# A change to a kernel

A Trainium2 kernel in raw Bass. Each change is traced through the code before it is run; then its result is given, and at the end why.

## The inputs

From the reference program:

~~~python
D_MODEL = 1024
BATCH = 1
SEQ = 256
DEPTH = 2
DEC_BATCH = 8
DEC_SEQ = 8
PAST_LEN = 1024
PAGE_SIZE = 128
N_MIXERS = 2
N_LAYERS_A = (DEPTH + 1) // 2
N_LAYERS_B = DEPTH // 2
H_A = 8
HD_A = 64
A_IN = 2 * H_A * HD_A + 2 * H_A * HD_A + H_A * 2 * HD_A
H_B = 16
KV_B = 4
HD_B = 64
H_I = 8
D_I = 64
IDX_ROT = D_I // 2
TOPK_MAX = 256
B_IN = H_B * HD_B + 2 * KV_B * HD_B + H_I * D_I + D_I + H_I
ROPE_THETA = 500000.0
ROT_FRAC = 4
N_EXPERTS = 16
N_GROUPS = 4
E_PER_GROUP = N_EXPERTS // N_GROUPS
TOP_K = 2
D_FF = 512
P_DIM = 256
ALPHA = (2 * DEPTH) ** 0.25
BETA = (8 * DEPTH) ** -0.25
LN_EPS = 1e-5
RMS_EPS = 1e-5
Q_BLOCK = 128
kernel_name = 'hybrid_diffattn_dsa_moe_step'
F32 = jnp.float32
~~~

The reference program's inputs, by name, type and shape:

~~~text
x_prompt: float32 [1, 256, 1024]
x_sample: float32 [8, 8, 1024]
cache_a_k: float32 [1, 80, 128, 16, 64]
cache_a_v: float32 [1, 80, 128, 8, 128]
cache_b_k: float32 [1, 80, 128, 4, 64]
cache_b_v: float32 [1, 80, 128, 4, 64]
cache_b_kidx: float32 [1, 80, 128, 64]
page_table: int32 [8, 8]
p_prompt: float32 [2, 1, 256, 256]
p_sample: float32 [2, 8, 8, 256]
a_w_in: float32 [1, 1024, 3072]
a_w_out: float32 [1, 1024, 1024]
a_lam_q1: float32 [1, 64]
a_lam_k1: float32 [1, 64]
a_lam_q2: float32 [1, 64]
a_lam_k2: float32 [1, 64]
a_subln: float32 [1, 128]
b_w_in: float32 [1, 1024, 2120]
b_w_out: float32 [1, 1024, 1024]
ln_g: float32 [2, 2, 1024]
ln_b: float32 [2, 2, 1024]
router_w: float32 [1024, 16]
router_b: float32 [16]
moe_w_gate: float32 [2, 16, 1024, 512]
moe_w_up: float32 [2, 16, 1024, 512]
moe_w_down: float32 [2, 16, 512, 1024]
ple_proj: float32 [2, 256, 1024]
ple_gate_w: float32 [2, 1024, 1024]
ple_gate_b: float32 [2, 1024]
~~~

## The kernel

This version passes the check below. Parts that the changes do not touch are left out, as marked.

~~~python
from contextlib import ExitStack
import numpy as np
import concourse.bass as bass
from concourse import mybir
F32 = mybir.dt.float32
I32 = mybir.dt.int32
U32 = mybir.dt.uint32
ALU = mybir.AluOpType
ACT = mybir.ActivationFunctionType
AX = mybir.AxisListType
D = 1024
P = 128
KD = D // P
SEQ = 256
DB, DQ = 8, 8
NS = DB * DQ
TOK = SEQ + NS
TILES = ((0, 128), (128, 128), (256, NS))
PAGE = 128
NPAGE = 8
PAST = PAGE * NPAGE
NK = PAST + NS
HA, HB, KVB, HI, HD = 8, 16, 4, 8, 64
NE, NG, EG, FF, PD = 16, 4, 4, 512, 256
FK = FF // P
A_IN = 3 * D
B_IN = HB * HD + 2 * KVB * HD + HI * HD + HD + HI
OFF_K, OFF_V, OFF_QI, OFF_KI, OFF_WI = 1024, 1280, 1536, 2048, 2112
SEL_PROMPT, SEL_SAMPLE = 64, 256
# ... lines 30 to 32 left out
IDX_SCALE = (HI ** -0.5) * (HD ** -0.5)
LAM_INIT = 0.2
OUT_GAIN = 1.0 - LAM_INIT
BIG = 1e30
# ... lines 37 to 42 stand in the diff
def const_layout():
    at, out = 0, {}
    for name, n in (("ident", 128), ("causal", 2 * 256), ("newmask", DB * NS), ("fold", 128), ("c0", 1), ("c1", 1),
                    ("eps", 1), ("cosA", 3 * 8), ("sinA", 3 * 8), ("cosI", 3 * 16), ("sinI", 3 * 16),
# ... lines 47 to 66 left out
    for row in range(P):
# ... lines 68 to 76 left out
    for name, half in (("A", 8), ("I", 16)):
# ... lines 78 to 118 left out
        self.items, self.landed, self.used, self.total = {}, [], [], [0] * SLOTS
    def add(self, name, used, dmas=1):
# ... lines 121 to 152 left out
def build(nc, x_prompt, x_sample, cache_a_k, cache_a_v, cache_b_k, cache_b_v, cache_b_kidx, page_table,
# ... lines 154 to 156 left out
    stream = plan()
    pool_pages = cache_a_k.shape[1]
    with ExitStack() as ctx:
        def sb(name, shape, dt=F32):
            return ctx.enter_context(nc.sbuf_tensor(name, shape, dt))
        sems = {}
        def S(name):
            base = stage_of(name)[0]
            if base not in sems:
                sems[base] = ctx.enter_context(nc.semaphore(base))
            return sems[base]
        def at(name, value):
            base, layer = stage_of(name)
            return S(name), value + (PER_LAYER[base] if layer else 0)
        ring = sb("ring", [P, SLOTS, 4096])
        X = sb("X", [P, 3, D])
        XT = sb("XT", [P, KD, TOK])
        QKV = sb("QKV", [P, 3, A_IN])
        KT = sb("KT", [P, KD, TOK])
        QB = sb("QB", [P, 2048])
        PR = sb("PR", [P, NK])
        KP = sb("KP", [P, 2048])
        OR = sb("OR", [P, 2048])
        SM = sb("SM", [P, 2, 512])
# ... lines 181 to 183 left out
        G = sb("G", [P, 14, 48])
        small = sb("small", [P, 152])
        pt_sb = sb("pt_sb", [1, DB * NPAGE], page_table.dtype)
        PS = ctx.enter_context(nc.psum_tensor("PS", [P, 8, 512], F32))
        PSF = PS[:, :, :].rearrange("p b n -> p (b n)")
        def cst(name, rows=P):
            a, n = CONST[name]
            return C[0:rows, a:a + n]
        ident = cst("ident")
        causal = cst("causal").rearrange("p (t k) -> p t k", t=2)
# ... lines 194 to 200 left out
        ATP = G[:, :, :].rearrange("p m n -> p (m n)")[:, 0:512].rearrange("p (c n) -> p c n", c=2)
        QZI = KP[:, 0:1024].rearrange("p (u c q) -> p u c q", u=2, c=2)
# ... lines 203 to 208 stand in the diff
        QIB = QB[:, 1024:1536].rearrange("p (u r) -> p u r", u=4)
        WS = QB[:, 1536:1792].rearrange("p (u r) -> p u r", u=4)
        QCUR = SM[:, :, 0:256].rearrange("p u (h r) -> p u h r", h=HA)
        FOLD = SM[:, :, 256:384]
        SMF = SM[:, :, :].rearrange("p u n -> p (u n)")
        OB = SMF.rearrange("p (b u d) -> p b u d", b=DB, u=2)
        SELB = OR[:, 0:NK]
        HALF = 512 + NS
        PICK, SORTED = PR[:, 0:HALF], PR[:, HALF:HALF + SEL_SAMPLE]
        TURNED_SORTED = PR[:, HALF + SEL_SAMPLE:HALF + 2 * SEL_SAMPLE].rearrange("p (c r) -> p c r", c=2)
        SCORE, ABOVE, EQUAL = (QKV[:, t, B_IN:B_IN + HALF] for t in range(3))
        LEAST, TIES = small[:, 148:149], small[:, 149:150]
        PB = OR[:, NK:NK + 512].rearrange("p (t k) -> p t k", t=2)
        lamt = OR[:, 0:256].rearrange("p (m d) -> p m d", m=4)
        NMAX, SUMS, RC = small[:, 8:16], small[:, 16:24], small[:, 24:32]
        SUBLN, SGN, NLAM = small[:, 0:1], small[:, 1:2], small[:, 2:3]
        RMS = small[:, 32:64]
        STATS = small[:, 64:100].rearrange("p (t n) -> p t n", t=3)
# ... lines 227 to 233 stand in the diff
        MSG = QF[:, 4096:5120].rearrange("p (u n) -> p u n", u=2)
        MH = QF[:, 5120:6144].rearrange("p (u n) -> p u n", u=2)
# ... lines 236 to 243 left out
        places = nc.dram_tensor("places", [NE * 128, D], F32).ap()
# ... lines 245 to 248 left out
        landed = [S(f"ring_landed{s}") for s in range(SLOTS)]
# ... lines 250 to 254 left out
        def item(name):
            n = stream.items[name]
            return n, n % SLOTS
        def token_rows(prompt, sample, t):
            t0, n = TILES[t]
# ... lines 260 to 262 left out
        def _(sp):
            def place(name):
                n, s = item(name)
                if n >= SLOTS:
                    sp.wait_ge(*at(stream.used[n - SLOTS][0], stream.used[n - SLOTS][1]))
                return s
            def columns(name, w, c0, c1, rows_together):
# ... lines 270 to 272 left out
                sp.dma_start(ring[:, s, 0:KD * (c1 - c0)].rearrange("p (k n) -> p k n", k=KD),
                             view[:, :, c0:c1]).then_inc(landed[s], 16)
# ... lines 275 to 282 left out
            def pages(b, par, first):
                for j in range(NPAGE):
# ... lines 285 to 293 left out
                    elif j == 0:
                        sp.wait_ge(*at("pv_mm", b - 1))
# ... lines 296 to 303 left out
            sp.wait_ge(*at("kt_page_mm", 16 * DB))
            for j in range(2):
                columns(("a_out", j), a_w_out[0], 512 * j, 512 * j + 512, False)
            sp.wait_ge(*at("pv_mm", DB))
            for layer in range(2):
                n0 = stream.items[("moe", layer, 0, 0)]
                def expert(e, j, wait):
# ... lines 311 to 313 left out
                    sp.dma_start(ring[:, s, :], w[layer, bass.ds(e, 1)].rearrange("a (p k) n -> (a p) (k n)", p=P))\
                      .then_inc(landed[s], 16)
                for j in range(6):
                    n = n0 + j - SLOTS
                    before = layer == 0 and n < 6
                    expert(j // 3, j, (lambda: None) if before else
                           (lambda n=n: sp.wait_ge(*at(stream.used[n][0], stream.used[n][1]))))
# ... lines 321 to 424 left out
        def _(pe):
            pe.wait_ge(*at("ident_landed", 16))
            def transposed(layer, stage, view, ready, tiles=(0, 1, 2), banks=(0, 1, 2, 3)):
                first = TURNED[layer][stage]
                for u in range(2 * len(tiles)):
                    t, half = tiles[u // 2], u % 2
                    n = TILES[t][1]
                    if half == 0:
                        ready(t)
                    if u >= len(banks):
                        pe.wait_ge(*at(f"turn{layer}_evac", first + u - len(banks) + 1))
                    for j in range(4):
                        ins = pe.transpose(PS[:, banks[u % len(banks)], j * 128:j * 128 + n], view(t, 4 * half + j)[0:n],
                                           ident[0:n, 0:n])
                    ins.then_inc(S(f"turn{layer}_mm"), 1)
# ... lines 440 to 462 left out
            def prompt_stages(layer, m):
                v0 = (2 * D + m * 128 if layer == 0 else OFF_V + (m // 2) * 64)
                w, heads = (128, 1) if layer == 0 else (64, 2)
                def query():
                    if layer == 0:
                        pe.wait_ge(*at("qchunk", m + 1))
                    for t in range(2):
                        q = PSM[0][:, t, :] if layer == 0 else QKV[:, t, m * 128:m * 128 + 128]
                        ins = pe.transpose(PS[:, 7, 128 * t:128 * t + 128], q, ident)
                    ins.then_inc(S(f"pq{layer}_mm"), 1)
                def scores(qt):
                    if qt == 0:
                        pe.wait_ge(*at(f"pq{layer}_evac", m + 1))
                    else:
                        pe.wait_ge(*at(f"pmask{layer}", m * 2 + 1))
                    kw = 128 * (qt + 1)
                    for c in range(2):
                        kt = KTF[:, bass.ds(m * TOK, kw)] if layer == 0 else KT[:, m // 2, 0:kw]
                        ins = pe.matmul(PS[:, 7, c * 256:c * 256 + kw], QZ[:, c, 128 * qt:128 * qt + 128], kt,
                                        start=True, stop=True)
                    ins.then_inc(S(f"ps{layer}_mm"), 1)
                def turn(qt):
                    if qt == 0:
                        pe.wait_ge(*at(f"pmask{layer}", m * 2 + 2))
                    else:
                        pe.wait_ge(*at(f"po{layer}", m * 2 + 1))
                    pe.wait_ge(*at(f"pw{layer}", m * 2 + (qt + 1)))
                    for c in range(heads):
                        for kt in range(qt + 1):
                            ins = pe.transpose(PS[:, 7, (2 * c + kt) * 128:(2 * c + kt + 1) * 128],
                                               PSM[qt][:, c, kt * 128:kt * 128 + 128], ident)
                    ins.then_inc(S(f"pat{layer}_mm"), 1)
                def values(qt):
                    pe.wait_ge(*at(f"pat{layer}_evac", m * 2 + (qt + 1)))
                    for c in range(heads):
                        for kt in range(qt + 1):
                            ins = pe.matmul(PS[:, 7, c * w:c * w + w], ATP[:, c, kt * 128:kt * 128 + 128],
                                            QKV[:, kt, bass.ds(v0, w)], start=(kt == 0), stop=(kt == qt))
                    ins.then_inc(S(f"po{layer}_mm"), 1)
                return (query, lambda: scores(0), lambda: scores(1), lambda: turn(0), lambda: values(0),
                        lambda: turn(1), lambda: values(1))
            transposed(0, "tokens", lambda t, k: stream_chunk(X, t, k), lambda t: pe.wait_ge(*at(f"x_landed{t}", 16)))
# ... lines 505 to 508 left out
            pe.wait_ge(*at("turn0_evac", TURNED[0]["keys"] + 6))
# ... lines 510 to 522 left out
            def page_scores(b, par, j):
# ... lines 524 to 533 left out
                ins.then_inc(S("score_mm"), 1)
            def batch_a(b, par, i):
# ... lines 536 to 543 left out
                pe.wait_ge(*at("o_evac", b + 1))
# ... lines 545 to 549 left out
                ins.then_inc(S("score_mm"), 1)
                pe.wait_ge(*at("po0", b * 2 + 2))
                pe.wait_ge(*at("fold_ready", b + 1))
                for u in range(3):
                    for j in range(4 * u, min(4 * u + 4, 9)):
                        keys = min(128, NK - 128 * j)
                        c0 = (j % 4) * 128
# ... lines 557 to 560 left out
                for j in range(NPAGE + 1):
                    keys = min(128, NK - 128 * j)
# ... lines 563 to 569 left out
                ins.then_inc(S("pv_mm"), 1)
            pe.sem_inc(S("score_mm"), 1)
            with pe.Fori(0, DB // 2) as i:
                batch_a(i * 2, 0, i)
# ... lines 574 to 582 stand in the diff
                ins.then_inc(S("so_t0_mm"), 1)
            pe.wait_ge(*at("turn0_evac", TURNED[0]["outputs"] + 4))
            pe.wait_ge(*at("so_t0_evac", 8))
# ... lines 586 to 625 left out
            def experts_sparse(layer):
                n0 = stream.items[("moe", layer, 0, 0)]
                def slot_of(i, j):
                    s = (n0 + j) % SLOTS
                    pe.wait_ge(landed[s], i * 16 + stream.landed[n0 + j])
# ... lines 631 to 642 left out
                def expert(i, par, e, m):
                    p1 = 0 if m == 128 else 64
                    pe.wait_ge(*at(f"xe_evac{layer}", e + 1))
                    if m == 128:
                        rows(par, 64, 4).then_inc(S(f"second_mm{layer}"), 1)
# ... lines 648 to 660 left out
                    rows(1 - par, 0, 4).then_inc(S(f"rows_mm{layer}"), 1)
# ... lines 662 to 740 left out
            def gated_input(layer):
                n, s = item(("ple_p", layer))
                wp = ring[:, s, 0:2048].rearrange("p (k n) -> p k n", k=2)
                pe.wait_ge(landed[s], stream.landed[n])
# ... lines 745 to 754 left out
                for u in range(6):
                    j, t = u // 3, u % 3
                    t0, rows = TILES[t]
                    if t == 0:
                        ng, sg = item(("ple_g", layer, j))
                        pe.wait_ge(landed[sg], stream.landed[ng])
# ... lines 761 to 772 left out
            transposed(1, "tokens", lambda t, k: stream_chunk(X, t, k), lambda t: pe.wait_ge(*at("gated0", 4 + t)))
            pe.wait_ge(*at("turn1_evac", 6))
            project("qkv_mm1", [("b_in", j) for j in range(5)], [512] * 4 + [B_IN - 2048], "qkv_evac1")
            pe.wait_ge(*at("qkv_evac1", 15))
# ... lines 777 to 796 left out
            for m in range(2):
                query_chunk("pi", m, OFF_QI + m * 128)
            for u in range(8):
                m, qt = u // 2, u % 2
                if qt == 0:
# ... lines 802 to 810 stand in the diff
            pe.wait_ge(*at("pi_relu", 8))
            n, s = item("kidx")
            pe.wait_ge(landed[s], stream.landed[n])
            kx = ring[:, s, :].rearrange("p (r j e) -> p r j e", r=4, j=NPAGE)
# ... lines 815 to 853 left out
            pe.wait_ge(*at("sorted", SEL_SAMPLE // 8))
            for c in range(2):
                ins = pe.transpose(PS[:, 4, 128 * c:128 * c + 128], SORTED[:, 128 * c:128 * c + 128], ident)
            ins.then_inc(S("sort_mm"), 1)
            pe.wait_ge(*at("sort_evac", 1))
            for c in range(2):
# ... lines 860 to 897 stand in the diff
                    pe.matmul(PS[64 * c:64 * c + 64, 6, 0:NS], QBB[:, b, c, :], KT[:, 5 + c, 0:NS], start=True, stop=False)
                for c in range(2):
# ... lines 900 to 915 stand in the diff
                    keys = min(128, NK - 128 * j)
                    if j % 4 == 0:
                        pe.wait_ge(*at("bat_evac", b * 3 + (j // 4 + 1)))
                    for c in range(2):
                        v = vb[:, bb, j, c * 128:c * 128 + 128] if j < NPAGE else \
                            QKV[0:NS, 2, OFF_V + c * 128:OFF_V + c * 128 + 128]
# ... lines 922 to 927 stand in the diff
            transposed(1, "outputs", lambda t, k: QKV[:, t, 128 * k:128 * k + 128], lambda t: None, (0, 1))
            pe.wait_ge(*at("ob", 4 * DB))
            for u in range(2):
                for j in range(4):
                    ins = pe.transpose(PS[:, 4 + u, j * 128:j * 128 + 128],
                                       SMF[:, (4 * u + j) * 128:(4 * u + j + 1) * 128], ident)
                ins.then_inc(S("so_t1_mm"), 1)
            pe.wait_ge(*at("turn1_evac", TURNED[1]["outputs"] + 4))
# ... lines 936 to 942 left out
        def _(act):
            def copy(dst, src, sem=None, scale=None):
                ins = act.activation(dst, src, ACT.Copy) if scale is None else \
                    act.activation(dst, src, ACT.Copy, scale=scale)
                if sem is not None:
                    ins.then_inc(S(sem), 1)
            def copy_transposed(layer, stage, dst, tiles=(0, 1, 2), scale=None, banks=(0, 1, 2, 3)):
                first = TURNED[layer][stage]
                for u in range(2 * len(tiles)):
                    t, half = tiles[u // 2], u % 2
                    t0, n = TILES[t]
# ... lines 954 to 974 left out
            def prompt_stages(layer, m):
                def query():
                    act.wait_ge(*at(f"pq{layer}_mm", m + 1))
                    for c in range(2):
                        copy(QZ[64 * c:64 * c + 64, c, :], PS[64 * c:64 * c + 64, 7, 0:256],
                             f"pq{layer}_evac" if c else None)
                def exponentials(qt):
                    act.wait_ge(*at(f"pmax{layer}", m * 2 + (qt + 1)))
                    for c in range(2):
                        x, col = PSM[qt][:, c, :], 4 + 2 * qt + c
                        ins = act.activation(x, x, ACT.Exp, bias=NMAX[:, col:col + 1], accum_out=SUMS[:, col:col + 1])
                    ins.then_inc(S(f"pexp{layer}"), 1)
                def turned(qt):
                    act.wait_ge(*at(f"pat{layer}_mm", m * 2 + (qt + 1)))
                    kw = 128 * (qt + 1)
                    if layer == 0:
                        copy(ATP[:, 0, 0:kw], PS[:, 7, 0:kw], "pat0_evac")
                    else:
                        copy(ATP[:, :, 0:kw], PS[:, 7, :].rearrange("p (c k) -> p c k", c=2)[:, :, 0:kw], "pat1_evac")
                return query, exponentials, turned
# ... lines 995 to 997 left out
            act.wait_ge(*at("sums", 1))
            act.activation(small[:, 4:6], small[:, 6:8], ACT.Exp).then_inc(S("exp_or_root"), 1)
            def batch_a(b, par):
                query, exponentials, turned = prompt_stages(0, b)
                stages = {0: query, 2: lambda: exponentials(0), 3: lambda: (turned(0), exponentials(1)),
                          5: lambda: turned(1)}
                for j in range(NPAGE):
                    act.wait_ge(*at("kt_page_mm", b * 16 + (2 * j + 1)))
                    act.wait_ge(*at("score_mm", b * 9 + (max(j - 1, 0) + 1)))
# ... lines 1007 to 1012 left out
                for u in range(3):
                    act.wait_ge(*at("at_mm", b * 3 + (u + 1)))
                    keys, m = (128, 4) if u < 2 else (NS, 1)
# ... lines 1016 to 1019 left out
            act.sem_inc(S("kt_evac_act"), 2)
            act.sem_inc(S("exp_done"), 1)
# ... lines 1022 to 1028 stand in the diff
            for u in range(4):
                act.wait_ge(*at("so_t0_mm", u + 1))
                for hp in range(2):
                    src = PS[:, 4 + u, :].rearrange("p (b c t r) -> p b c t r", b=2, c=2, t=4)[:, :, hp, :, 8 * hp:8 * hp + 8]
# ... lines 1033 to 1039 left out
            def experts(layer):
# ... lines 1041 to 1044 left out
                act.activation(G[0:NS, 0, 32:48], PS[0:NS, 4, 32:48], ACT.Sigmoid).then_inc(S(f"aff{layer}"), 1)
# ... lines 1046 to 1139 left out
            copy(WS, PS[:, 7, 0:4 * NS].rearrange("p (u n) -> p u n", u=4), "bt_evac_act")
            for m in range(2):
                copy_query_chunk("pi", m)
            for u in range(8):
# ... lines 1144 to 1150 stand in the diff
                for half in range(2):
                    act.wait_ge(*at("kidx_mm", 2 * r + half + 1))
# ... lines 1153 to 1157 left out
            act.activation(RELU_NEW, PS[:, 7, 0:4 * NS], ACT.Relu).then_inc(S("si_relu"), 1)
# ... lines 1159 to 1165 left out
                if h % 2 == 0 and h < 6:
                    copy_index_keys(h // 2 + 1)
# ... lines 1168 to 1186 stand in the diff
                               accum_out=SUMS[:, b % 2:b % 2 + 1]).then_inc(S("expb_done"), 1)
                for u in range(3):
# ... lines 1189 to 1196 stand in the diff
                for hp in range(2):
                    src = PS[64 * hp:64 * hp + 64, 4 + u, :].rearrange("p (b h c q) -> p b h c q", b=4, h=8, c=2)[:, :, :, hp, :]
                    for bb in range(4):
# ... lines 1200 to 1207 left out
        def _(ve):
            chain = {"name": "vector_chain", "n": 0, "i": None, "per": 0}
            def link(ins):
                chain["n"] += 1
                ins.then_inc(S(chain["name"]), 1)
                ve.wait_ge(*at(chain["name"], chain["n"] if chain["i"] is None else
                               chain["i"] * chain["per"] + chain["n"]))
# ... lines 1215 to 1220 left out
            def rotate(t, c0, heads, half, cos, sin, tag):
                n = TILES[t][1]
                rot = 2 * half
                x = QKV[0:n, t, c0:c0 + heads * HD].rearrange("p (h d) -> p h d", h=heads)
                x4 = x[:, :, 0:rot].rearrange("p h (u f) -> p h u f", u=2)
                cs = cst(cos)[0:n, t * half:(t + 1) * half].unsqueeze(1).unsqueeze(1).to_broadcast([n, heads, 2, half])
                sn = cst(sin)[0:n, t * half:(t + 1) * half].unsqueeze(1).to_broadcast([n, heads, half])
                t1 = PR[0:n, 0:heads * rot].rearrange("p (h u f) -> p h u f", h=heads, u=2)
                t2 = PR[0:n, 512:512 + heads * rot].rearrange("p (h u f) -> p h u f", h=heads, u=2)
                ve.tensor_tensor(t2[:, :, 0, :], x4[:, :, 1, :], sn, ALU.mult)
                ve.tensor_tensor(t2[:, :, 1, :], x4[:, :, 0, :], sn, ALU.mult)
                link(ve.tensor_tensor(t1, x4, cs, ALU.mult))
                ve.tensor_tensor(x4[:, :, 0, :], t1[:, :, 0, :], t2[:, :, 0, :], ALU.subtract)
                ins = ve.tensor_tensor(x4[:, :, 1, :], t1[:, :, 1, :], t2[:, :, 1, :], ALU.add)
                if tag:
                    ins.then_inc(S(tag), 1)
                else:
                    link(ins)
            def prompt_stages(layer, m):
                def scores(qt):
                    kw = 128 * (qt + 1)
                    ve.wait_ge(*at(f"ps{layer}_mm", m * 2 + (qt + 1)))
                    s3 = PS[:, 7, :].rearrange("p (c k) -> p c k", c=2)[:, :, 0:kw]
                    bias = (causal if layer == 0 else PB)[:, qt, 0:kw].unsqueeze(1).to_broadcast([P, 2, kw])
                    ve.scalar_tensor_tensor(PSM[qt], s3, SCALE, bias, ALU.mult, ALU.add).then_inc(S(f"pmask{layer}"), 1)
                    ve.wait_ge(*at(f"pmask{layer}", m * 2 + (qt + 1)))
                    ve.tensor_reduce(NMAX[:, 4 + 2 * qt:6 + 2 * qt], PSM[qt], AX.X, ALU.max, negate=True)\
                      .then_inc(S(f"pmax{layer}"), 1)
                def weights(qt):
                    ve.wait_ge(*at(f"pexp{layer}", m * 2 + (qt + 1)))
                    rc = RC[:, 4 + 2 * qt:6 + 2 * qt]
                    link(ve.reciprocal(rc, SUMS[:, 4 + 2 * qt:6 + 2 * qt]))
                    p0, p1 = PSM[qt][:, 0, :], PSM[qt][:, 1, :]
                    if layer == 0:
                        link(ve.tensor_tensor(rc[:, 1:2], rc[:, 1:2], NLAM, ALU.mult))
                        link(ve.tensor_scalar(p0, p0, rc[:, 0:1], None, ALU.mult))
                        ve.scalar_tensor_tensor(p0, p1, rc[:, 1:2], p0, ALU.mult, ALU.add).then_inc(S("pw0"), 1)
                    else:
                        ve.tensor_scalar(p0, p0, rc[:, 0:1], None, ALU.mult)
                        ve.tensor_scalar(p1, p1, rc[:, 1:2], None, ALU.mult).then_inc(S("pw1"), 1)
                def outputs(qt):
                    ve.wait_ge(*at(f"po{layer}_mm", m * 2 + (qt + 1)))
                    ve.tensor_scalar(QKV[:, qt, bass.ds(m * 128, 128)], PS[:, 7, 0:128], 1.0, None, ALU.mult)\
                      .then_inc(S(f"po{layer}"), 1)
                return scores, weights, outputs
            link(ve.memset(small[:, 8:152], 1.0))
            link(ve.memset(X[NS:P, 2, :], 0.0))
            ve.memset(QB[:, :], 0.0).then_inc(S("qb_zero"), 1)
# ... lines 1269 to 1273 left out
            ve.tensor_reduce(small[:, 6:8], l2, AX.X, ALU.add).then_inc(S("sums"), 1)
            ve.wait_ge(*at("sums", 1))
            ve.memset(OR[:, :], 0.0).then_inc(S("or_cleared"), 1)
# ... lines 1277 to 1281 left out
            ve.wait_ge(*at("exp_or_root", 1))
# ... lines 1283 to 1287 left out
            for c in range(2):
                for hp in range(2):
                    src = PS[64 * c:64 * c + 64, 0, :].rearrange("p (t h b q) -> p t h b q", t=4, h=2, b=DB)[:, :, hp]
                    dst = QBA[64 * c:64 * c + 64, :, hp::2, hp * 16 + c * 8:hp * 16 + c * 8 + 8]\
                        .rearrange("p b t q -> p t b q")
                    ve.tensor_copy(dst, src).then_inc(S("qb0"), 1)
# ... lines 1294 to 1296 left out
            def batch_a(b, par):
                scores, weights, outputs = prompt_stages(0, b)
# ... lines 1299 to 1302 left out
                ve.tensor_copy(PSM[0], QKV[:, 0:2, bass.ds(b * 128, 128)]).then_inc(S("qchunk"), 1)
                for j in range(NPAGE):
                    ve.wait_ge(*at("kt_page_mm", b * 16 + (2 * j + 2)))
                    ve.wait_ge(*at("score_mm", b * 9 + (max(j - 1, 0) + 1)))
# ... lines 1307 to 1310 left out
                ve.wait_ge(*at("score_mm", b * 9 + 5))
                link(ve.tensor_reduce(small[:, 4:5], PS[:, 4, :], AX.X, ALU.max))
                ve.wait_ge(*at("score_mm", b * 9 + 10))
# ... lines 1314 to 1323 left out
                ve.wait_ge(*at("pv_mm", b + 1))
                ve.tensor_copy(OR[:, bass.ds(b * 256, 256)], PS[:, 6, 256:512]).then_inc(S("o_evac"), 1)
            ve.wait_ge(*at("places_zeroed", 128))
            ve.sem_inc(S("kt_evac_dve"), 2)
            ve.sem_inc(S("o_evac"), 1)
            with ve.Fori(0, DB // 2) as i:
                loop(i, 10 + 12)
# ... lines 1331 to 1357 stand in the diff
                    ve.wait_ge(*at(f"out_mm{layer}", u + 1))
                    for p0, p1, c0, c1 in pieces(t, 512):
                        x = X[0:p1 - p0, t, 512 * j + c0:512 * j + c1]
# ... lines 1361 to 1368 left out
            def norm(layer, which, prepare):
# ... lines 1370 to 1383 left out
                        ve.wait_ge(*at(f"norm_landed{layer}{which}", 32))
                        link(ve.tensor_tensor(x, x, GAIN[0:n], ALU.mult))
                        ve.tensor_tensor(x, x, SHIFT[0:n], ALU.add).then_inc(S(f"normed{layer}{which}"), 1)
# ... lines 1387 to 1393 stand in the diff
                ve.wait_ge(*at("router_b_landed", 16))
                link(ve.tensor_tensor(g3(1), g3(0), G[:, 13, 0:NE].unsqueeze(1).to_broadcast([P, 3, NE]), ALU.add))
                s4 = G[:, 1, :].rearrange("p (g e) -> p g e", g=12)
# ... lines 1397 to 1429 left out
                ve.memset(G[NS:P, 8, 32:48], 0.0).then_inc(S(f"mask_ready{layer}"), 1)
                link(ve.memset(MH[:, 0, :], 0.0))
                link(ve.memset(WHERE[:, 3 * NE:], -1.0))
                t0, t1 = g3(1), g3(2)
# ... lines 1434 to 1448 left out
                ve.tensor_copy(COUNT[0:1, NE:NE + 1], G[0:1, 11, 0:1]).then_inc(S(f"dispatch_ready{layer}"), 1)
# ... lines 1450 to 1469 left out
                    ve.tensor_tensor(SEL[:, par], cst("place").unsqueeze(1).to_broadcast([P, 3, 128]),
                                     WHERE[:, bass.ds(e * 3, 3)].unsqueeze(2).to_broadcast([P, 3, 128]),
                                     ALU.is_equal).then_inc(S(f"sel_ready{layer}"), 1)
# ... lines 1473 to 1505 left out
            def experts_dense(layer):
# ... lines 1507 to 1510 left out
                with ve.Fori(0, NE // 2) as i:
                    loop(i, 6 + 4 + 2)
                    for u in range(7):
# ... lines 1514 to 1522 left out
                        if u >= 1:
# ... lines 1524 to 1528 left out
                            for half in range(2):
                                p0 = 0 if t < 2 or half == 0 else NS
                                acc = ACC[0:n, t, 512 * half:512 * half + 512]
# ... lines 1532 to 1565 left out
                ve.wait_ge(*at(f"gated{layer}", 6))
            norm(0, 0, residual(0))
            norm(0, 1, experts(0))
# ... lines 1569 to 1583 stand in the diff
                  .then_inc(S("doubled"), 1)
            ve.wait_ge(*at("doubled", 3))
            ve.wait_ge(*at("spread_landed", 16))
# ... lines 1587 to 1595 left out
            for c in range(2):
                for h2 in range(2):
                    for g2 in range(2):
                        src = PS[64 * h2:64 * h2 + 64, 5, :].rearrange("p (c g k b q) -> p c g k b q", c=2, g=2, k=2, b=DB)
                        dst = QBB[64 * g2:64 * g2 + 64, :, c, :]\
                            .rearrange("p b (g k h q) -> p b g k h q", g=2, k=2, h=2)[:, :, g2, :, h2, :]
                        ve.tensor_copy(dst, src[:, c, g2].rearrange("p k b q -> p b k q")).then_inc(S("bt_evac_dve"), 1)
            ve.wait_ge(*at("bt_mm", 7))
            for h2 in range(2):
                for b2 in range(2):
                    src = PS[64 * h2:64 * h2 + 64, 6, 0:256].rearrange("p (c r b q) -> p c r b q", c=4, r=4, b=2)[:, :, :, b2]
# ... lines 1607 to 1653 stand in the diff
            for rank, (values, least, ties) in enumerate((
                    (first, LEAST[0:NS], TIES[0:NS]), (second, small[0:NS, 150:151], small[0:NS, 151:152]))):
                link(ve.tensor_tensor(taken, first, second, ALU.is_ge if rank == 0 else ALU.is_lt))
# ... lines 1657 to 1669 left out
            ve.tensor_scalar(SELB[NS:P, 512:NK], PICK[NS:P, :], BIG, None, ALU.mult).then_inc(S("selection"), 1)
            for b in range(DB):
                scores, weights, outputs = prompt_stages(1, b)
# ... lines 1673 to 1676 left out
                ve.wait_ge(*at("sb_mm", b + 1))
# ... lines 1678 to 1684 left out
                for j in range(4):
                    c0 = 256 + (j % 2) * 64
                    src = PS[32 * j:32 * j + 32, 6, c0:c0 + 64].unsqueeze(1).to_broadcast([32, 2, 64])
# ... lines 1688 to 1713 left out
~~~

## The check

Each version is built for the chip and then run in the instruction-level simulator with its race detector on. The run must end, and the outputs must be finite and agree with the reference within bounds. A version can fail by a data race, a semaphore race, a deadlock, NaN or inf, wrong values, a read of memory that it has not written, or a refusal by the build. The simulator fills memory that was never written with NaN and refuses most reads of bytes that still belong to an earlier tile.

## Change 1, to the kernel above

~~~diff
--- before.py
+++ after.py
@@ -37,6 +37,7 @@
 NEG, PICKED = -2e38, -3e38
 INDEX_BANK = (2, 3, 4, 7)
 AT_BANK = (7, 0, 1)
+AT_BANK_B = (0, 1, 4)
 TURNED = ({"tokens": 0, "keys": 6, "outputs": 12, "router": 16, "gate": 22},
           {"tokens": 0, "outputs": 6, "router": 10, "gate": 16})
 SLOTS = 6
@@ -203,6 +204,7 @@
         KPG = KP[:, :].rearrange("p (u k n) -> p u k n", u=2, k=KD)
         KBT = KP[:, :].rearrange("p (c n) -> p c n", c=2)
         KIT = KP[:, :].rearrange("p (u n) -> p u n", u=2)
+        SQUARES = (KP[:, 0:D], KP[:, D:2 * D], QB[:, 0:D], QB[:, D:2 * D])
         GAIN, SHIFT = KP[:, 0:D], KP[:, D:2 * D]
         QBA = QB[:, :].rearrange("p (b h r) -> p b h r", b=DB, h=HA)
         QBB = QB[:, 0:1024].rearrange("p (b c r) -> p b c r", b=DB, c=2)
@@ -227,7 +229,7 @@
         MV = small[:, 100:106].rearrange("p (t n) -> p t n", t=3)
         RSTD = small[:, 106:109]
         WI = small[:, 110:134].rearrange("p (t h) -> p t h", t=3)
-        TOP8 = small[:, 134:142]
+        TOP8 = OR[:, NK + 512:NK + 528].rearrange("p (t n) -> p t n", t=2)
         DUP_K, DUP_I = B_IN, B_IN + 512
         QF = QKV[:, :, :].rearrange("p t n -> p (t n)")
         ACC = QF[:, 0:3072].rearrange("p (t n) -> p t n", t=3)
@@ -574,9 +576,10 @@
                 batch_a(i * 2 + 1, 1, i)
             pe.wait_ge(*at("kt_evac_act", 8 * DB + 2))
             pe.wait_ge(*at("kt_evac_dve", 8 * DB + 2))
-            pe.wait_ge(*at("or_normed", 1))
-            transposed(0, "outputs", lambda t, k: QKV[:, t, 128 * k:128 * k + 128], lambda t: None, (0, 1))
+            transposed(0, "outputs", lambda t, k: QKV[:, t, 128 * k:128 * k + 128],
+                       lambda t: pe.wait_ge(*at("or_normed", t + 1)), (0, 1))
             for u in range(4):
+                pe.wait_ge(*at("or_normed", 3 + u // 2))
                 for j in range(4):
                     ins = pe.transpose(PS[:, 4 + u, j * 128:j * 128 + 128],
                                        OR[:, (4 * u + j) * 128:(4 * u + j + 1) * 128], ident)
@@ -802,9 +805,10 @@
                     pe.wait_ge(*at("pi_evac", m + 1))
                 if u >= 2:
                     pe.wait_ge(*at("pi_relu", u - 1))
+                kw = 128 * (qt + 1)
                 for c in range(2):
-                    ins = pe.matmul(PS[:, 2 + u % 2, c * 256:c * 256 + 256],
-                                    QZI[:, m % 2, c, 128 * qt:128 * qt + 128], KT[:, 4, 0:256], start=True, stop=True)
+                    ins = pe.matmul(PS[:, 2 + u % 2, c * 256:c * 256 + kw],
+                                    QZI[:, m % 2, c, 128 * qt:128 * qt + 128], KT[:, 4, 0:kw], start=True, stop=True)
                 ins.then_inc(S("pis_mm"), 1)
                 if qt == 1 and m + 2 < 4:
                     query_chunk("pi", m + 2, OFF_QI + (m + 2) * 128)
@@ -860,38 +864,41 @@
                 ins = pe.matmul(PS[0:NS, 5, 128 * c:128 * c + 128], TURNED_SORTED[:, 1 - c, NS:P], cst("reversal"),
                                 start=True, stop=True)
             ins.then_inc(S("sort_mm"), 1)
+            def keys_turn(b, v):
+                r, bb = b // 2, b % 2
+                n, s = item(("kb", r))
+                if bb == 0 and v == 2:
+                    pe.wait_ge(landed[s], stream.landed[n])
+                kb = ring[:, s, :].rearrange("p (b j n) -> p b j n", b=2, j=NPAGE)
+                if b >= 1:
+                    pe.wait_ge(*at("kbt_evac", 4 * (b - 1) + (v + 2) % 4 + 1))
+                for c in range(2):
+                    for j in range(2):
+                        ins = pe.transpose(PS[:, v, c * 256 + j * 128:c * 256 + j * 128 + 128],
+                                           kb[:, bb, 2 * v + j, c * 128:c * 128 + 128], ident)
+                ins.then_inc(S("kbt_mm"), 1)
             def batch_b(b):
                 r, bb = b // 2, b % 2
-                n, s = item(("kb", r))
                 nv, sv = item(("vb", r))
-                if bb == 0:
-                    pe.wait_ge(landed[s], stream.landed[n])
-                kb = ring[:, s, :].rearrange("p (b j n) -> p b j n", b=2, j=NPAGE)
                 vb = ring[:, sv, :].rearrange("p (b j n) -> p b j n", b=2, j=NPAGE)
-                query, scores0, scores1, turn0, values0, turn1, values1 = prompt_stages(1, b)
-                for v in range(4):
-                    if b >= 1:
-                        pe.wait_ge(*at("kbt_evac", 4 * (b - 1) + v + 1))
-                    for c in range(2):
-                        for j in range(2):
-                            ins = pe.transpose(PS[:, v, c * 256 + j * 128:c * 256 + j * 128 + 128],
-                                               kb[:, bb, 2 * v + j, c * 128:c * 128 + 128], ident)
-                    ins.then_inc(S("kbt_mm"), 1)
-                    for stage in ((query,), (scores0,), (), (scores1,))[v]:
-                        stage()
+                _, scores0, scores1, turn0, values0, turn1, values1 = prompt_stages(1, b)
+                keys_turn(b, 0)
+                scores0()
+                keys_turn(b, 1)
+                scores1()
                 if b == 0:
                     pe.wait_ge(*at("selection", 1))
                 if b >= 1:
                     pe.wait_ge(*at("expb_done", b))
-                for half in range(2):
-                    pe.wait_ge(*at("kbt_evac", 4 * b + 2 * half + 2))
+                for half in (1, 0):
+                    pe.wait_ge(*at("kbt_evac", 4 * b + (2 if half else 4)))
                     for c in range(2):
                         pe.matmul(PS[64 * c:64 * c + 64, 4 + half, :], QBB[:, b, c, :],
                                   KBT[:, c, 512 * half:512 * half + 512], start=True, stop=False)
                     for c in range(2):
                         pe.matmul(PS[64 * c:64 * c + 64, 4 + half, :], spread[:, b, :],
                                   SELB[:, 512 * half:512 * half + 512], start=False, stop=True)
-                    (turn0, values0)[half]()
+                    (values0, turn0)[half]()
                 if b >= 1:
                     pe.wait_ge(*at("ob", 4 * b))
                 for c in range(2):
@@ -900,16 +907,22 @@
                     ins = pe.matmul(PS[64 * c:64 * c + 64, 6, 0:NS], spread[:, b, :], SELB[:, PAST:NK],
                                     start=False, stop=True)
                 ins.then_inc(S("sb_mm"), 1)
+                if b < DB - 1:
+                    keys_turn(b + 1, 2)
                 turn1()
+                if b < DB - 1:
+                    keys_turn(b + 1, 3)
                 values1()
-                pe.wait_ge(*at("po1", b * 2 + 2))
                 pe.wait_ge(*at("expb_done", b + 1))
                 for u in range(3):
                     for j in range(4 * u, min(4 * u + 4, 9)):
                         keys = min(128, NK - 128 * j)
                         c0 = (j % 4) * 128
-                        ins = pe.transpose(PS[0:keys, AT_BANK[u], c0:c0 + 128], PR[:, 128 * j:128 * j + keys], ident)
+                        ins = pe.transpose(PS[0:keys, AT_BANK_B[u], c0:c0 + 128], PR[:, 128 * j:128 * j + keys], ident)
                     ins.then_inc(S("bat_mm"), 1)
+                if b < DB - 1:
+                    pe.wait_ge(*at("po1", b * 2 + 2))
+                    prompt_stages(1, b + 1)[0]()
                 if bb == 0:
                     pe.wait_ge(landed[sv], stream.landed[nv])
                 for j in range(NPAGE + 1):
@@ -922,6 +935,9 @@
                         ins = pe.matmul(PS[64 * c:64 * c + 64, 6, 256:384], AT[0:keys, j, 64 * c:64 * c + 64], v,
                                         start=(j == 0), stop=(j == NPAGE))
                 ins.then_inc(S("pvb_mm"), 1)
+            keys_turn(0, 2)
+            keys_turn(0, 3)
+            prompt_stages(1, 0)[0]()
             for b in range(DB):
                 batch_b(b)
             pe.wait_ge(*at("kbt_evac", 4 * DB))
@@ -1022,7 +1038,12 @@
             with act.Fori(0, DB // 2) as i:
                 batch_a(i * 2, 0)
                 batch_a(i * 2 + 1, 1)
-            act.wait_ge(*at("sums", 3))
+            act.wait_ge(*at("score_mm", 9 * DB + 1))
+            for t in range(4):
+                act.wait_ge(*(at("po0", 16) if t < 2 else at("o_evac", DB + 1)))
+                act.activation(SQUARES[t], QKV[:, t, 0:D] if t < 2 else OR[:, D * (t - 2):D * (t - 1)], ACT.Square)\
+                   .then_inc(S("exp_or_root"), 1)
+            act.wait_ge(*at("sums", 5))
             act.activation(RMS[:, 0:32], RMS[:, 0:32], ACT.Sqrt, bias=cst("eps"), scale=1.0 / 128)\
                .then_inc(S("exp_or_root"), 1)
             copy_transposed(0, "outputs", XT, (0, 1), small[:, 3:4])
@@ -1144,7 +1165,10 @@
                 act.wait_ge(*at("pis_mm", u + 1))
                 if u >= 2:
                     act.wait_ge(*at("pi_added", u - 1))
-                act.activation(SM[:, u % 2, :], PS[:, 2 + u % 2, :], ACT.Relu).then_inc(S("pi_relu"), 1)
+                kw = 128 * (u % 2 + 1)
+                act.activation(SM[:, u % 2, :].rearrange("p (c k) -> p c k", c=2)[:, :, 0:kw],
+                               PS[:, 2 + u % 2, :].rearrange("p (c k) -> p c k", c=2)[:, :, 0:kw], ACT.Relu)\
+                   .then_inc(S("pi_relu"), 1)
                 if u % 2 == 1 and u // 2 + 2 < 4:
                     copy_query_chunk("pi", u // 2 + 2)
             def copy_index_keys(r):
@@ -1168,19 +1192,23 @@
             act.wait_ge(*at("sort_mm", 1))
             copy(TURNED_SORTED, PS[:, 4, 0:256].rearrange("p (c r) -> p c r", c=2), "sort_evac")
             act.wait_ge(*at("pq1_zero", 1))
+            def copy_keys(b, v):
+                act.wait_ge(*at("kbt_mm", 4 * b + (v + 2) % 4 + 1))
+                if b >= 1 and v == 2:
+                    act.wait_ge(*at("sb_mm", b))
+                copy(KBT[:, :, 256 * v:256 * v + 256], PS[:, v, :].rearrange("p (c n) -> p c n", c=2), "kbt_evac")
+            copy_keys(0, 2)
+            copy_keys(0, 3)
+            prompt_stages(1, 0)[0]()
             for b in range(DB):
-                query, exponentials, turned = prompt_stages(1, b)
-                for v in range(4):
-                    act.wait_ge(*at("kbt_mm", 4 * b + v + 1))
-                    if b >= 1 and v == 0:
-                        act.wait_ge(*at("sb_mm", b))
-                    copy(KBT[:, :, 256 * v:256 * v + 256], PS[:, v, :].rearrange("p (c n) -> p c n", c=2), "kbt_evac")
-                    if v == 0:
-                        query()
-                    if v == 2:
-                        exponentials(0)
+                _, exponentials, turned = prompt_stages(1, b)
+                copy_keys(b, 0)
+                copy_keys(b, 1)
+                exponentials(0)
                 exponentials(1)
                 turned(0)
+                if b < DB - 1:
+                    copy_keys(b + 1, 2)
                 turned(1)
                 act.wait_ge(*at("row_maxb", b + 1))
                 act.activation(PR[:, :], PSF[:, 2048:2048 + NK], ACT.Exp, bias=NMAX[:, b % 2:b % 2 + 1], scale=SCALE,
@@ -1189,8 +1217,11 @@
                     act.wait_ge(*at("bat_mm", b * 3 + u + 1))
                     keys, m = (128, 4) if u < 2 else (NS, 1)
                     copy(AT[0:keys, 4 * u:4 * u + m, :],
-                         PS[0:keys, AT_BANK[u], 0:128 * m].rearrange("p (j r) -> p j r", j=m),
+                         PS[0:keys, AT_BANK_B[u], 0:128 * m].rearrange("p (j r) -> p j r", j=m),
                          "bat_evac")
+                if b < DB - 1:
+                    copy_keys(b + 1, 3)
+                    prompt_stages(1, b + 1)[0]()
             copy_transposed(1, "outputs", XT, (0, 1))
             for u in range(2):
                 act.wait_ge(*at("so_t1_mm", u + 1))
@@ -1331,27 +1362,17 @@
                 batch_a(i * 2, 0)
                 batch_a(i * 2 + 1, 1)
             loop_end(DB // 2)
-            for t in range(2):
-                o = QKV[:, t, 0:D]
-                ve.wait_ge(*at("pv_mm", DB)) if t == 0 else None
-                link(ve.tensor_tensor(SMF, o, o, ALU.mult))
-                link(ve.tensor_reduce(RMS[:, 8 * t:8 * t + 8], SMF.rearrange("p (h d) -> p h d", h=8), AX.X, ALU.add))
-            ve.wait_ge(*at("o_evac", DB + 1))
-            for t in range(2):
-                o = OR[:, D * t:D * t + D]
-                link(ve.tensor_tensor(SMF, o, o, ALU.mult))
-                ve.tensor_reduce(RMS[:, 16 + 8 * t:24 + 8 * t], SMF.rearrange("p (h d) -> p h d", h=8), AX.X, ALU.add)\
+            for t in range(4):
+                ve.wait_ge(*at("exp_or_root", t + 2))
+                ve.tensor_reduce(RMS[:, 8 * t:8 * t + 8], SQUARES[t].rearrange("p (h d) -> p h d", h=8), AX.X, ALU.add)\
                   .then_inc(S("sums"), 1)
-                ve.wait_ge(*at("sums", t + 2))
-            ve.wait_ge(*at("exp_or_root", 2))
+            ve.wait_ge(*at("exp_or_root", 6))
             link(ve.reciprocal(RMS[:, 0:32], RMS[:, 0:32]))
             for t in range(4):
                 o = (QKV[:, t, 0:D] if t < 2 else OR[:, D * (t - 2):D * (t - 1)]).rearrange("p (h d) -> p h d", h=8)
-                ins = ve.tensor_tensor(o, o, RMS[:, 8 * t:8 * t + 8].unsqueeze(2).to_broadcast([P, 8, 128]), ALU.mult)
-                if t == 3:
-                    ins.then_inc(S("or_normed"), 1)
-                else:
-                    link(ins)
+                ve.tensor_tensor(o, o, RMS[:, 8 * t:8 * t + 8].unsqueeze(2).to_broadcast([P, 8, 128]), ALU.mult)\
+                  .then_inc(S("or_normed"), 1)
+            ve.wait_ge(*at("or_normed", 4))
             def residual(layer):
                 def part(j, t):
                     u = 3 * j + t
@@ -1387,7 +1408,6 @@
                 ve.wait_ge(*at(f"normed{layer}{which}", 3))
             def experts(layer):
                 g3 = lambda m: G[:, m, 0:48].rearrange("p (t e) -> p t e", t=3)
-                g12 = lambda m, w=12: G[:, m, 0:w]
                 ve.memset(G[:, 0, :], 1.0).then_inc(S(f"aff_ones{layer}"), 1)
                 ve.wait_ge(*at("stored", 96 if layer == 0 else 96 + 144))
                 ve.wait_ge(*at(f"aff{layer}", 1))
@@ -1569,15 +1589,18 @@
             gated_input(0)
             ve.memset(QB[:, 0:1792], 0.0).then_inc(S("qb_zero"), 1)
             ve.memset(OR[:, 0:NK], 0.0).then_inc(S("or_zero"), 1)
+            ve.memset(QZI, 0.0).then_inc(S("pi_zero"), 1)
             for t, (t0, n) in enumerate(TILES):
-                ve.wait_ge(*at("qkv_evac1", 12 + t + 1))
+                ve.wait_ge(*at("qkv_evac1", 6 + t + 1))
                 rotate(t, 0, HB + KVB, 8, "cosA", "sinA", None)
-                rotate(t, OFF_QI, HI + 1, 16, "cosI", "sinI", "rotated1")
-                ve.wait_ge(*at("rotated1", t + 1))
                 k = QKV[0:n, t, OFF_K:OFF_V].rearrange("p (g d) -> p g d", g=KVB)
                 dk = QKV[0:n, t, DUP_K:DUP_K + 512].rearrange("p (g u d) -> p g u d", g=KVB, u=2)
                 for u in range(2):
                     ve.tensor_copy(dk[:, :, u, :], k)
+            for t, (t0, n) in enumerate(TILES):
+                ve.wait_ge(*at("qkv_evac1", 12 + t + 1))
+                rotate(t, OFF_QI, HI + 1, 16, "cosI", "sinI", "rotated1")
+                ve.wait_ge(*at("rotated1", t + 1))
                 ve.tensor_scalar(WI[0:n, t, :], QKV[0:n, t, OFF_WI:B_IN], IDX_SCALE, None, ALU.mult)
                 ki = QKV[0:n, t, OFF_KI:OFF_WI].unsqueeze(1).to_broadcast([n, 2, HD])
                 ve.tensor_copy(QKV[0:n, t, DUP_I:DUP_I + 128].rearrange("p (u d) -> p u d", u=2), ki)\
@@ -1607,47 +1630,44 @@
                     dst = QIB[64 * b2:64 * b2 + 64, :, 64 * b2:64 * b2 + 64]\
                         .rearrange("p r (c h q) -> p r c h q", c=4, h=2)[:, :, :, h2, :]
                     ve.tensor_copy(dst, src.rearrange("p c r q -> p r c q")).then_inc(S("bt_evac_dve"), 1)
-            ve.wait_ge(*at("gated0", 6))
-            ve.memset(KP[:, 0:1024], 0.0).then_inc(S("pi_zero"), 1)
-            def pick(values, rounds):
-                for _ in range(rounds):
-                    link(ve.max(TOP8[0:values.shape[0]], values))
-                    link(ve.match_replace(values, TOP8[0:values.shape[0]], values, PICKED))
             for u in range(8):
                 m, t = u // 2, u % 2
+                kw = 128 * (t + 1)
                 ve.wait_ge(*at("pi_relu", u + 1))
                 for c in range(2):
-                    s, w, acc = SM[:, u % 2, 256 * c:256 * c + 256], WI[:, t, 2 * m + c:2 * m + c + 1], PB[:, t, :]
-                    ins = ve.tensor_scalar(acc, s, w, None, ALU.mult) if m == 0 and c == 0 else \
-                        ve.scalar_tensor_tensor(acc, s, w, acc, ALU.mult, ALU.add)
+                    s, w, acc = SM[:, u % 2, 256 * c:256 * c + kw], WI[:, t, 2 * m + c:2 * m + c + 1], PB[:, t, 0:kw]
+                    start = causal[:, t, 0:kw] if m == 0 and c == 0 else acc
+                    ins = ve.scalar_tensor_tensor(acc, s, w, start, ALU.mult, ALU.add)
                     if c:
                         ins.then_inc(S("pi_added"), 1)
                         ve.wait_ge(*at("pi_added", u + 1))
                     else:
                         link(ins)
+            for r in range(SEL_PROMPT // 8):
+                for t in range(2):
+                    ins = ve.max(TOP8[:, t, :], PB[:, t, 0:128 * (t + 1)])
+                link(ins)
+                for t in range(2):
+                    row = PB[:, t, 0:128 * (t + 1)]
+                    ins = ve.match_replace(row, TOP8[:, t, :], row, PICKED)
+                link(ins)
             for t in range(2):
-                link(ve.tensor_scalar(SMF[:, 0:256], causal[:, t, :], -1.0, NEG, ALU.is_lt, ALU.mult))
-                link(ve.tensor_scalar(SMF[:, 256:512], causal[:, t, :], -1.0, None, ALU.is_gt))
-                link(ve.tensor_tensor(PB[:, t, :], PB[:, t, :], SMF[:, 256:512], ALU.mult))
-                link(ve.tensor_tensor(PB[:, t, :], PB[:, t, :], SMF[:, 0:256], ALU.add))
-                pick(PB[:, t, :], SEL_PROMPT // 8)
-                link(ve.tensor_scalar(PB[:, t, :], PB[:, t, :], -2.5e38, -BIG, ALU.is_gt, ALU.mult))
-                link(ve.tensor_tensor(PB[:, t, :], PB[:, t, :], causal[:, t, :], ALU.add))
+                row = PB[:, t, 0:128 * (t + 1)]
+                link(ve.tensor_scalar(row, row, -2.5e38, -BIG, ALU.is_gt, ALU.mult))
+                link(ve.tensor_tensor(row, row, causal[:, t, 0:128 * (t + 1)], ALU.add))
             ve.wait_ge(*at("si_sum_mm", 9))
             ve.wait_ge(*at("or_zero", 1))
-            for place, rows, src in ((PICK, P, 5), (SCORE, P, 5)):
-                ve.tensor_copy(place[:, 0:512], PS[:, 5, :])
-                ve.memset(place[0:NS, 512:HALF], PICKED)
-                ins = ve.tensor_tensor(place[NS:P, 512:HALF], PS[0:NS, 6, 0:NS], cst("selnew", NS), ALU.add)
-            link(ins)
+            ve.tensor_copy(SCORE[:, 0:512], PS[:, 5, :])
+            ve.memset(SCORE[0:NS, 512:HALF], PICKED)
+            link(ve.tensor_tensor(SCORE[NS:P, 512:HALF], PS[0:NS, 6, 0:NS], cst("selnew", NS), ALU.add))
             ve.wait_ge(*at("kidx_evac", 8))
             ve.wait_ge(*at("sis_mm", 9))
             ve.memset(QZ, 0.0).then_inc(S("pq1_zero"), 1)
             for r in range(SEL_SAMPLE // 8):
-                largest = SORTED[:, 8 * r:8 * r + 8]
-                ve.max(largest, PICK).then_inc(S("sorted"), 1)
+                largest, left = SORTED[:, 8 * r:8 * r + 8], SCORE if r == 0 else PICK
+                ve.max(largest, left).then_inc(S("sorted"), 1)
                 ve.wait_ge(*at("sorted", r + 1))
-                link(ve.match_replace(PICK, largest, PICK, PICKED))
+                link(ve.match_replace(PICK, largest, left, PICKED))
             ve.wait_ge(*at("sort_mm", 2))
             first, second = SORTED[0:NS, :], PS[0:NS, 5, 0:SEL_SAMPLE]
             taken, other = PICK[0:NS, 0:SEL_SAMPLE], PICK[0:NS, SEL_SAMPLE:2 * SEL_SAMPLE]
~~~

### Trace

1. The hunks, in order.
- `AT_BANK_B = (0, 1, 4)`: layer-1 probability transposes leave banks 7, 0, 1.
- `SQUARES`: four 1024-column views over `KP` and `QB`.
- `TOP8` moves to `OR[:, 1600:1616]`, two rows of 8.
- TensorE: `or_normed` is waited per tile; index scores narrow to `kw`.
- TensorE: `keys_turn` is split out, bank order 2, 3, 0, 1; `half` runs 1, 0; the `po1` wait moves behind the `bat_mm` transposes; query is hoisted one trip.
- ScalarE: four `Square` activations on `exp_or_root`; `Sqrt` waits `sums` 5; Relu narrows; `copy_keys` follows the new order.
- VectorE: reduces read `SQUARES`; `or_normed` counts 4; `g12` is dropped; `QZI` memset moves up; the rotation loop is split; top-64 picking is rewritten; `SCORE` alone is filled and feeds round 0.

2. Squares. `exp_or_root` is 1 after the `Exp`, 2 to 5 after the squares, 6 after `Sqrt`; VectorE waits `t + 2` and 6. `sums` is 1, then 2 to 5; `Sqrt` waits 5. Sources: `po0` 16 covers `QKV`, `o_evac` 9 covers `OR`. Do the writes to `KP` and `QB` overtake layer-0 readers? `score_mm` 73 is the pre-increment plus 9 × 8, so all score matmuls are complete; VectorE's `KPG` writes precede those matmuls. TensorE waits `or_normed` 1, 2 for `QKV` tiles; u = 0, 1 read `OR[0:1024]` under 3, u = 2, 3 read `OR[1024:2048]` under 4. The counts agree. Other users of `exp_or_root` in the left-out lines are not printed.

3. `kbt_mm` and `kbt_evac` numbering. Issue order per batch is v = 2, 3, 0, 1 on both engines, and `(v + 2) % 4 + 1` gives 1, 2, 3, 4. ScalarE order: (0,2), (0,3), (0,0), (0,1), (1,2), (1,3), (1,0), (1,1). TensorE issues `keys_turn` in the same sequence. `half` 1 needs v = 2, 3, count `4b + 2`; `half` 0 needs `4b + 4`. `KBT` reuse: `copy_keys(b, 2)` waits `sb_mm` b, and the other three copies follow it on ScalarE behind their own `kbt_mm` waits, which come from later TensorE work.

4. Deadlock test, b = 0 into b = 1. TensorE: `keys_turn(0,0)`, scores0, `keys_turn(0,1)`, scores1, half 1, turn0 (needs `pw1` 1, from `exponentials(0)`, which ScalarE reaches after copies needing only `kbt_mm` 3, 4), half 0, values0 (needs `turned(0)`), `sb_mm`, `keys_turn(1,2)` (`kbt_evac` 1), turn1, `keys_turn(1,3)`, values1. ScalarE's `copy_keys(1,2)` needs `kbt_mm` 5 and `sb_mm` 1, both issued before turn1, so `turned(1)` is reached. `copy_keys(1,3)` and the query copy come after the three `bat_evac` copies; TensorE's query needs only `po1` 2. At b = 7 the guards skip all hoisted calls and `kbt_evac` ends at 32. No cycle forms among the printed lines; VectorE's lines 1673 to 1684 are partly left out.

5. Banks 0 and 1 hold both keys and probabilities. Is key data in bank 0 read before the `bat` transposes overwrite it? Half 0 waited `kbt_evac` `4b + 4` earlier on TensorE, which closes that direction. The reverse: `keys_turn(b+1, 0)` writes bank 0 and waits only `kbt_evac` `4b + 3`. Before it stand the value matmuls with `pe.wait_ge(*at("bat_evac", b * 3 + (j // 4 + 1)))` at j = 0, 4, 8, so all three copies are complete. Bank 4: u = 2 writes `PS[0:64, 4, 0:128]` after `expb_done` `b + 1`, when the `Exp` over banks 4 to 6 is done and the row maximum preceded it. The next write of bank 4, half 0 of b + 1, follows `bat_evac` `3b + 3`. ScalarE copies bank 0 while TensorE writes 1 and 4, which are different banks.

6. Bank 7. The hoisted query waits `po1` `2b + 2`, the last VectorE read of the bank for batch b. Does the query copy overwrite `QZ` under a reader? Scores1 of b completed, shown by `pmask1` `2b + 2` waited in turn0. The first query, before the loop, follows `si_relu` work consumed by left-out matmuls. ScalarE's `QZ` copy stays behind `pq1_zero`. The removed `po1` wait guarded only bank 7, which the transposes no longer use. Accumulation groups in banks 5, 4, 6 each still open with `start=True` per partition half.

7. `QZI` memset. It loses `ve.wait_ge(*at("gated0", 6))`, but `gated_input(0)` ends with that same wait, and `norm` ends with `normed` 3, which covers the `GAIN`, `SHIFT` reads of `KP`. `QZI` spans `KP[:, 0:1024]`, the old range. Whether another engine writes `KP` between the new and old position lies in left-out lines.

8. Split rotation. Project order gives `qkv_evac1` = 3j + t + 1 for chunk j, matching the old `12 + t + 1` for j = 4. Heads 0 to 19 span columns 0 to 1279, chunks 0 to 2, so `6 + t + 1` is chunk 2. `rotate(..., None)` ends in `link`, which covers the read of `k`. The `dk` copies write columns 2120 to 2631 with no increment. Does the next instruction conflict? The following `rotate` writes `PR` and other `QKV` columns, so it does not. The later `doubled` increment sits on a later VectorE instruction. Chunk 4 evacuation ends at column 2119, disjoint from `dk`.

9. Prompt selection. `PB` is `OR[1088:1600]`, `TOP8` directly after, within 2048. Matmul, Relu and accumulation all use `0:kw`, as does `scores` for its bias, so unwritten columns are never read. Each round links after the second `max` and the second `match_replace`; the two tiles are disjoint. Masked entries start from `causal`, taken as 0 or −1e30 from the old `is_lt -1.0` test; its values are left out. They then sit near −1e30, below valid scores and above −2.5e38. Row 10 of tile 0 picks 11 valid and 53 masked entries; the final `causal` add masks them again. Unpicked masked entries reach −2e30, finite. Tile 0 has 128 columns for 64 picks, at least 64 remain.

10. Sample selection. `SCORE` is written in full by three disjoint writes, linked on the last. Round 0 reads `SCORE` and `match_replace` writes all of `PICK`; `sorted` 1 separates it from `max`. Later rounds read `PICK`. `SCORE` is unchanged for the later threshold lines.

11. Weighing. No printed line shows a race, cycle or unwritten read. The riskiest access is `keys_turn(b+1, 0)` writing bank 0 after the probability copy, closed by the `bat_evac` waits in the value loop. Remaining doubt lies in left-out lines: layer offsets of `exp_or_root`, `sums` and `or_normed`, and users of `KP`. The version is expected to pass.

Verdict before the run: it passes the check (chance of passing: 66 in 100).

### Result

The version failed with a data race.

~~~text
RaceCondition: Single-core race (core 0)
READ(QKV) without proper synchronization with prior op WRITE(QKV) which is DVE instruction #845, but this READ is only synchronized with DVE instructions through #844.
Prior Instruction I-10546 : DVE TensorScalarPtr wait:S[po#_mm]>=32 out=[dt.float32@QKV_set+3968:[[9216, 128], [1, 128]]] in=[dt.float32@PS_set+3584:[[4096, 128], [1, 128]], 1] op0=AluOpType.mult reverse0=False op1=AluOpType.bypass reverse1=False apply_transpose=False is_tensor_scalar_addr=False is_scalar_tensor_tensor=False is_tensor_tensor_scan=False negate_second_output=False  update:S[po#]++1
Current Instruction I-6694 :  PE Matmult out=[dt.float32@PS_set+1920:[[4096, 128], [1, 128]]] in=[dt.float32@C_set:[[2039, 128], [1, 128]], dt.float32@QKV_set+3968:[[9216, 128], [1, 128]]] start_tensor_calc=True stop_tensor_calc=True is_transpose=True tile_size=(128, 128) tile_position=(0, 0)  update:S[turn#_mm]++1
~~~

## Trying a fix

The message's prior write is VectorE #845: `outputs(1)` of layer 1, b = 7. Its offset 3968 is 3072 + 7 × 128, so `QKV[:, 1, 896:1024]`; its `po#_mm` 32 is layer 1's 16 behind an apparent offset of 16. The reader is the `transposed(1, "outputs", ...)` transpose with t = 1, k = 7, covered only through #844. `turn(1)` waits `po1` 15 and `pw1` 16, neither of which covers #845. The old wait gave 16 at b = 7; the change put it under `if b < DB - 1`, so the last is 14, at b = 6. Step 6 overlooked that it also guarded this read, whose `ready` is `None`. A repair can supply `po1` 16 before the transpose. Taking the wait out of the guard restores it; only the next query needs the guard.

~~~diff
--- before.py
+++ after.py
@@ -921,6 +921,6 @@
                         ins = pe.transpose(PS[0:keys, AT_BANK_B[u], c0:c0 + 128], PR[:, 128 * j:128 * j + keys], ident)
                     ins.then_inc(S("bat_mm"), 1)
+                pe.wait_ge(*at("po1", b * 2 + 2))
                 if b < DB - 1:
-                    pe.wait_ge(*at("po1", b * 2 + 2))
                     prompt_stages(1, b + 1)[0]()
                 if bb == 0:
~~~

At b = 7 TensorE now waits `po1` 16, the increment on the reported write, before any output transpose. For b below 7 nothing changes. The wait follows `values1` and the `bat_mm` increments, and the kernel before the change waited still earlier, so a new cycle is unlikely. Banks 0 to 3 are covered by `bat_evac` 24 and `kbt_evac` 32. The remaining risk is a hidden fault in later lines, or wrong values from the rewritten selection. Chance of passing: 88 in 100.

The patched version passed the check.

The run confirms that the missing wait was the only fault the check could find; the patched version was not run on a chip. The patch cures the fault and keeps every hoist of the change. At b = 7 the value matmuls, which do not need that write, wait for it too. A wait for `po1` 16 between `kbt_evac` `4 * DB` and `transposed(1, "outputs", ...)`, or in its `ready`, would serve too.

## Why change 1 failed

The rule comes from the Trainium skill, "Trainium Architecture — The Big Picture": engines run in parallel and are ordered only by semaphores. Before the change, the wait ahead of the probability transposes also ordered the last output write before the reader after the loop. A chip is exposed too (not run): the transpose can read the old query columns instead of the attention output when VectorE lags.

The trace in hindsight. Step 6 went wrong: "The removed `po1` wait guarded only bank 7, which the transposes no longer use." It looked only at the PSUM operand of the instruction that increments `po1`, and not at its output in `QKV`. Step 4 came within a line of the fault: "At b = 7 the guards skip all hoisted calls", but asked only about deadlock and the `kbt_evac` total, not which waits vanish on that trip. No step visited the reader after the loop. Step 11's "No printed line shows a race" is false, and so is its "Remaining doubt lies in left-out lines": the write, the guarded wait and the reader are all printed. The patched version differs from the failing one only in taking that wait out of the guard.

To carry over. When a wait moves under a guard that skips the last trip, list everything the incrementing instruction writes as well as reads, and check that the code after the loop still waits for the final count, or for something ordered after that instruction, before it reads what the instruction wrote or overwrites what it touched.
